# A change to a kernel

A Trainium2 kernel in raw Bass. Each change is traced through the code before it is run; then its result is given, and at the end why.

## The inputs

From the reference program:

~~~python
D_MODEL = 1024
BATCH = 1
SEQ = 256
DEPTH = 2
DEC_BATCH = 8
DEC_SEQ = 16
PAST_LEN = 128
CHUNK = 64
Q_BLOCK = 128
N_EVEN = (DEPTH + 1) // 2
N_ODD = DEPTH // 2
FOX_HEADS = 8
FOX_HD = 64
RET_HEADS = 4
RET_DK = 64
RET_DV = 128
ROPE_BASE = 10000.0
CONV_W = 31
CONV_CH = D_MODEL
N_GROUPS = 4
EXP_PER_GROUP = 8
TOP_K = 2
D_EXPERT = 256
EPS = 1e-6
FOX_W = FOX_HEADS * FOX_HD
RET_QK_W = RET_HEADS * RET_DK
RET_V_W = RET_HEADS * RET_DV
MIX_IN = 3 * FOX_W + FOX_HEADS + 2 * RET_QK_W + 2 * RET_V_W
MIX_OUT = FOX_W + RET_V_W
kernel_name = "hybrid_stream_encoder_step"
F32 = jnp.float32
_drawn_inputs = setup_inputs
def setup_inputs(seed: int = 0) -> dict:
    key = jax.random.key(seed)
    ks = list(jax.random.split(key, 32))
    def nrm(i, shape, scale):
        return scale * jax.random.normal(ks[i], shape, F32)
    return {
        'x_prompt': nrm(0, (BATCH, SEQ, D_MODEL), 1.0),
        'x_sample': nrm(1, (DEC_BATCH, DEC_SEQ, D_MODEL), 1.0),
        'cache_fox_k': nrm(2, (N_EVEN, DEC_BATCH, PAST_LEN, FOX_HEADS, FOX_HD), 1.0),
        'cache_fox_v': nrm(3, (N_EVEN, DEC_BATCH, PAST_LEN, FOX_HEADS, FOX_HD), 1.0),
        'cache_fox_logf': jax.nn.log_sigmoid(2.0 + nrm(4, (N_EVEN, DEC_BATCH, PAST_LEN, FOX_HEADS), 1.0)),
        'state_ret': nrm(5, (N_EVEN, DEC_BATCH, RET_HEADS, RET_DK, RET_DV), 0.5),
        'cache_conv': nrm(6, (N_ODD, DEC_BATCH, CONV_W - 1, CONV_CH), 0.5),
        'norm_mix': 1.0 + nrm(7, (DEPTH, D_MODEL), 0.02),
        'norm_ffn': 1.0 + nrm(8, (DEPTH, D_MODEL), 0.02),
        'w_in_mix': nrm(9, (N_EVEN, D_MODEL, MIX_IN), D_MODEL ** -0.5),
        'b_forget': 2.0 + nrm(10, (N_EVEN, FOX_HEADS), 0.5),
        'fox_q_gain': 1.0 + nrm(11, (N_EVEN, FOX_HD), 0.02),
        'fox_k_gain': 1.0 + nrm(12, (N_EVEN, FOX_HD), 0.02),
        'ret_gn_gain': 1.0 + nrm(13, (N_EVEN, RET_V_W), 0.02),
        'w_out_mix': nrm(14, (N_EVEN, MIX_OUT, D_MODEL), MIX_OUT ** -0.5),
        'w_pw1': nrm(15, (N_ODD, D_MODEL, 2 * CONV_CH), D_MODEL ** -0.5),
        'b_pw1': nrm(16, (N_ODD, 2 * CONV_CH), 0.02),
        'w_dw': nrm(17, (N_ODD, CONV_W, CONV_CH), CONV_W ** -0.5),
        'b_dw': nrm(18, (N_ODD, CONV_CH), 0.02),
        'conv_ln_g': 1.0 + nrm(19, (N_ODD, CONV_CH), 0.02),
        'conv_ln_b': nrm(20, (N_ODD, CONV_CH), 0.02),
        'w_pw2': nrm(21, (N_ODD, CONV_CH, D_MODEL), CONV_CH ** -0.5),
        'w_router_group': nrm(22, (DEPTH, D_MODEL, N_GROUPS), D_MODEL ** -0.5),
        'b_router_group': nrm(23, (DEPTH, N_GROUPS), 0.01),
        'w_router_expert': nrm(24, (DEPTH, D_MODEL, N_GROUPS * EXP_PER_GROUP), D_MODEL ** -0.5),
        'b_router_expert': nrm(25, (DEPTH, N_GROUPS * EXP_PER_GROUP), 0.01),
        'w_exp_gate': nrm(26, (DEPTH, N_GROUPS, EXP_PER_GROUP, D_MODEL, D_EXPERT), D_MODEL ** -0.5),
        'w_exp_up': nrm(27, (DEPTH, N_GROUPS, EXP_PER_GROUP, D_MODEL, D_EXPERT), D_MODEL ** -0.5),
        'w_exp_down': nrm(28, (DEPTH, N_GROUPS, EXP_PER_GROUP, D_EXPERT, D_MODEL), D_EXPERT ** -0.5),
    }
def setup_inputs(seed=0):
    import zlib
    import numpy as np
    out = dict(_drawn_inputs(seed))
    spreads = {}
    factors = {'fox_q_gain': 3.047, 'fox_k_gain': 3.114, 'conv_ln_b': 4.158}
    for name, (base, spread) in spreads.items():
        noise = np.random.default_rng([zlib.crc32(name.encode()), seed]).standard_normal(out[name].shape)
        drawn = base * np.exp(spread * noise) if base else spread * noise
        out[name] = __import__('jax').numpy.asarray(drawn.astype(out[name].dtype))
    for name, factor in factors.items():
        out[name] = (out[name] * factor).astype(out[name].dtype)
    return out
~~~

## The kernel

This version passes the check below. Parts that the changes do not touch are left out, as marked.

~~~python
from contextlib import ExitStack
import numpy as np
import concourse.bass as bass
from concourse import mybir
F32 = mybir.dt.float32
F32R = mybir.dt.float32r
I32 = mybir.dt.int32
ALU = mybir.AluOpType
ACT = mybir.ActivationFunctionType
AXX = mybir.AxisListType.X
P = 128
D = 1024
KD = D // P
NT = 3
TOK = NT * P
SEQ, NS, LS, PAST = 256, 8, 16, 128
FH, FD = 8, 64
RH, RK, RV = 4, 64, 128
MIX = 3 * FH * FD + 2 * RH * RK + 2 * RH * RV
QO, KO, VO = 0, FH * FD, 2 * FH * FD
# ... lines 21 to 24 left out
KEYS = PAST + LS
CONV_W, HIST = 31, 30
NG, EPG, NE, FE = 4, 8, 32, 256
NR = NG + NE
CAP = 64
QUAD = 4
NQ = NE // QUAD
MAXWIN = TOK // CAP
EPS = 1e-6
MIX_LOADS = 6 + NS
# ... lines 35 to 40 stand in the diff
def gammas():
    return 1.0 - 2.0 ** (-5.0 - np.arange(RH, dtype=np.float64))
def layout(parts):
    at, n = {}, 0
    for name, width in parts:
# ... lines 46 to 55 left out
def constants():
# ... lines 57 to 96 left out
    half = (p // RK)[:, None, None]
# ... lines 98 to 102 left out
class InOrder:
    def __init__(self, eng, own):
        self.eng, self.own, self.count, self.open = eng, own, {}, {}
    def do(self, ins, sem=None):
        sem = self.own if sem is None else sem
        n = self.count.get(id(sem), 0) + 1
        self.count[id(sem)] = n
        self.open[id(sem)] = (sem, n)
        ins.then_inc(sem, 1)
    def settle(self):
        for sem, n in self.open.values():
            self.eng.wait_ge(sem, n)
        self.open = {}
    def link(self, ins, sem=None):
        self.do(ins, sem)
        self.settle()
def bc(ap, dim, n):
    shape = list(ap.shape)
    return ap.unsqueeze(dim).to_broadcast(shape[:dim] + [n] + shape[dim:])
def build(nc, a, o):
    with ExitStack() as ctx:
        sems = {}
        def S(name):
            if name not in sems:
                sems[name] = ctx.enter_context(nc.semaphore(name))
            return sems[name]
        class Region:
            def __init__(self, start, end):
                self.n, self.end = start, end
            def __call__(self, name, shape, dt=F32):
                off = self.n
                self.n += (int(np.prod(shape[1:])) * 4 + 31) // 32 * 32
                assert self.n <= self.end, (name, self.n, self.end)
                return nc.alloc_sbuf_tensor_at(name, shape, dt, offset=off)
        limit = nc.sbuf_usable_end // 32 * 32
# ... lines 138 to 143 left out
        slot = [keep(f"slot{i}", [P, UNIT]) for i in range(LO)]
# ... lines 145 to 147 left out
        C = {n: cst[:, x0:x1] for n, (x0, x1) in CONSTS.items()}
        ident = C["ident"]
        rh = Region(hi_at, arena)
        PJ = rh("PJ", [P, NT, MIX])
# ... lines 152 to 162 left out
        MX = rh("MX", [P, 16])
# ... lines 164 to 169 left out
        over = Region(ra.n, limit)
        HN = over("HN", [P, NT, D])
        SQ = over("SQ", [P, NT, FH * FD])
        over = Region(ra.n, limit)
        PN = over("PN", [P, FH, P])
        KTC = ra("KTC", [P, NS, FH, KEYS])
        over = Region(ra.n, limit)
        SS = over("SS", [P, 2, TOK])
        ES = ra("ES", [P, FH * 2, KEYS])
        PT = ra("PT", [P, 2, TOK])
        over = Region(arena, limit)
# ... lines 181 to 198 left out
        rm = Region(arena, limit)
        XHI = rm("XHI", [P, NT, D], F32R)
        XLO = rm("XLO", [P, NT, D], F32R)
        XG = rm("XG", [P, KD, QUAD * CAP])
        G = rm("G", [P, NT * QUAD, CAP], F32R)
        GW = rm("GW", [P, NT * QUAD, CAP])
        GT = rm("GT", [P, 2, TOK], F32R)
        over = Region(rm.n, limit)
# ... lines 207 to 213 stand in the diff
        GATE = rm("GATE", [P, 2])
        HM = rm("HM", [P, KD, TOK])
        WR = rm("WR", [P, KD, NR])
        BR = rm("BR", [P, NR])
        LG = rm("LG", [P, NT, NR])
        OH = rm("OH", [P, NT, NG])
        E4 = rm("E4", [P, NT, NG])
        EQ = rm("EQ", [P, NT, NE])
        SE = rm("SE", [P, NT, NE])
        O1 = rm("O1", [P, NT, NE])
        O2 = rm("O2", [P, NT, NE])
        WG = rm("WG", [P, NT, NE])
# ... lines 226 to 247 stand in the diff
        w_in = a["w_in_mix"].rearrange("l (p k) n -> p (l k) n", k=KD)
        w_out = a["w_out_mix"].rearrange("l (p k) n -> p (l k) n", k=KD)
        w_pw1 = a["w_pw1"].rearrange("l (p k) n -> p (l k) n", k=KD)
        w_pw2 = a["w_pw2"].rearrange("l (k p) n -> p (l k) n", k=KD)
        w_gate = a["w_exp_gate"].rearrange("l g e (p k) f -> (l g e) p (k f)", k=KD)
        w_up = a["w_exp_up"].rearrange("l g e (p k) f -> (l g e) p (k f)", k=KD)
        w_down = a["w_exp_down"].rearrange("l g e (j p) n -> (l g e) p j n", p=P)
# ... lines 255 to 263 left out
        def _(sp):
# ... lines 265 to 271 left out
            for i in range(N_IN):
                if i >= LO:
                    sp.wait_ge(S("proj_done"), i - LO + 1)
                dst, full = unit("a", i)
                sp.dma_start(dst, w_in[:, :, cols(i):cols(i) + UCOL]).then_inc(full, 16)
            for i in range(4):
                sp.wait_ge(S("proj_done"), LO + i + 1)
                src = a["cache_fox_k" if i < 2 else "cache_fox_v"]
                src = src[0, 4 * (i % 2):4 * (i % 2) + 4].rearrange("b p h d -> p b (h d)")
                n = N_IN + i
                sp.dma_start(slot[n % LO][:, :].rearrange("p (b c) -> p b c", b=4), src).then_inc(
                    S(f"a_full{n % LO}"), 16)
            for i in range(4):
                if i < 2:
                    sp.wait_ge(S("proj_done"), N_IN - 1 + i)
                else:
# ... lines 288 to 318 stand in the diff
                elif n < 4:
                    sp.wait_ge(S("cachev_used"), 1)
                elif n < LO:
                    sp.wait_ge(S("wout_done"), n - 3)
# ... lines 323 to 343 stand in the diff
                    sp.dma_start(dst, w_pw1[:, :, c0:c0 + UCOL]).then_inc(full, 16)
# ... lines 345 to 355 stand in the diff
        @block.gpsimd
        def _(pool):
            for dst, src in ((CLF[:, :, :], a["cache_fox_logf"][0].rearrange("b p h -> p b h")),
# ... lines 359 to 362 left out
                pool.dma_start(dst, src).then_inc(S("mix_in"), 16)
# ... lines 364 to 366 left out
            def store(dst, src, sem="stored"):
                pool.dma_start(dst, src).then_inc(S(sem), 16)
# ... lines 369 to 393 left out
            for lay in range(2):
# ... lines 395 to 400 left out
                pool.dma_start(BR[:, NG:NR], row(a["b_router_expert"][lay], NE)).then_inc(S("router_in"), 16)
                if lay == 0:
# ... lines 403 to 409 left out
                    pool.dma_start(WDR[0:CONV_W, :], a["w_dw"][0]).then_inc(S("conv_in"), 16)
                    pool.dma_start(SMR[0:16, :], a["b_pw1"][0].rearrange("(c p) -> c p", p=P)
                                   ).then_inc(S("conv_in"), 16)
                    for i, name in enumerate(("b_dw", "conv_ln_g", "conv_ln_b")):
                        pool.dma_start(SMR[16 + 8 * i:24 + 8 * i, :], a[name][0].rearrange("(c p) -> c p", p=P)
# ... lines 415 to 420 stand in the diff
                        store(o["conv_sample"][0, b, HIST - LS:HIST, :], CS[LS * b:LS * (b + 1), :])
                    pool.wait_ge(S("stored"), 16 * (STATE_STORES + CONV_STORES))
            pool.wait_ge(S("moe_done"), 2)
# ... lines 424 to 430 left out
        def _(pe):
# ... lines 432 to 486 left out
            for i in range(2 * FH):
# ... lines 488 to 490 left out
                for t in range(NT):
                    c0 = (KO if isk else QO) + FD * h
# ... lines 493 to 551 left out
            def sample_out(h):
                pe.wait_ge(S("sT_ready"), h + 1)
                out = PS[:, 6, FD * h:FD * (h + 1)]
                mm(out, PT[:, h % 2, 2 * P:3 * P], PJ[:, 2, VO + FD * h:VO + FD * (h + 1)], start=True, stop=False,
                   skip_group_check=True)
                for par in range(2):
                    for j in range(4):
                        b = 2 * j + par
                        vc = slot[(N_IN + 2 + b // 4) % LO][:, :].rearrange("p (b c) -> p b c", b=4)
                        last = mm(out[32 * j:32 * j + 32, :], PT[:, h % 2, P * par + 32 * j:P * par + 32 * j + 32],
                                  vc[:, b % 4, FD * h:FD * (h + 1)], start=False, stop=par == 1,
                                  skip_group_check=True, tile_position=(0, 32 * j))
                last.then_inc(S("so_done"), 1)
            for h in range(FH + 1):
                if h < FH:
# ... lines 567 to 569 left out
                    for i in range(3):
                        src = PN[:, h, :] if i == 2 else ES[:, 2 * h + i, 0:PAST]
# ... lines 572 to 586 left out
            def ret_scores(h):
                if h >= 2:
                    pe.wait_ge(S("sd_ready"), h - 1)
                for t in range(NT):
                    tt = slice(P * t, P * (t + 1))
# ... lines 592 to 622 left out
                    last = mm(PS[:, 6 + j % 2, RV * h:RV * (h + 1)], KDS[:, h, :, :],
                              VM[:, j, RV * h:RV * (h + 1)], start=True, stop=True)
                last.then_inc(S("sstate_done"), 1)
# ... lines 626 to 632 stand in the diff
                        pe.wait_ge(S("x_mixed"), added + 2 * (u - 1))
# ... lines 634 to 639 stand in the diff
            project_out("a", N_IN + 4, HT, "wout_done", 0)
            def moe(lay, stream, base):
                pe.wait_ge(S("hn_ready"), NT * (2 * lay + 2))
                transpose_stream(NM)
                wait_stream(stream)
                pe.wait_ge(S("router_in"), 64 * (lay + 1))
# ... lines 646 to 650 left out
                pe.wait_ge(S("chosen"), lay + 1)
# ... lines 652 to 659 left out
                def gather(half):
                    for kk in range(4):
                        k = 4 * half + kk
                        out = PS[:, kk // 2, 256 * (kk % 2):256 * (kk % 2) + 256]
                        for t in range(NT):
                            for part, x in enumerate((XHI, XLO)):
                                v = x[:, t, :].rearrange("p (q k) -> p k q", k=KD)[:, k, :]
                                last = mm(out, v, G[:, QUAD * t:QUAD * (t + 1), :], start=t + part == 0,
# ... lines 668 to 726 stand in the diff
                                          y[:, pair, 512 * n:512 * (n + 1)], start=pair + part == 0,
                                          stop=pair + part == 2)
                        last.then_inc(S("sum_done"), 1)
                pe.wait_ge(S("steps_known"), lay + 1)
                n = pe.value_load(NW[0:1, lay:lay + 1], min_val=0, max_val=(MAXWIN - 1) * NQ) + NQ
                pe.wait_ge(S("g_ready"), base + 1)
                gather(0)
                pe.wait_ge(S("xg_ready"), base * 2 + 1)
# ... lines 735 to 747 left out
            for c in range(KD):
                bank = 2 * (c % 2) + (c // 2) % 2
# ... lines 750 to 756 left out
            pe.wait_ge(S("taps_ready"), 2)
# ... lines 758 to 760 left out
            for c in range(KD):
                m, cc = divmod(c, 2)
# ... lines 763 to 798 stand in the diff
            q = InOrder(act, S("act_step"))
            A = nc.scalar.activation
# ... lines 801 to 834 left out
            for g in range(3):
                nb = 3 if g < 2 else 2
                for b in range(3 * g, 3 * g + nb):
                    ins = A(KTC[FD:FD + FH, b, :, :], bc(PS[0:FH, 2 + g, KEYS * (b % 3):KEYS * (b % 3 + 1)], 1, FH),
# ... lines 839 to 843 left out
            def exps(h):
# ... lines 845 to 847 left out
                q.do(A(SS[:, h % 2, P:3 * P], SS[:, h % 2, P:3 * P], ACT.Exp,
                       bias=MX[:, 2 * (h % 2) + 1:2 * (h % 2) + 2],
# ... lines 850 to 893 left out
            def moe(lay, stream, base):
                act.wait_ge(S("x_mixed"), 8 * (lay + 1))
                act.wait_ge(S("stored"), 16 * (STATE_STORES + lay * CONV_STORES))
                norm_stats(2 * lay + 1, NM)
                stream_even(stream - 1, HM)
                act.wait_ge(S("gl_centred"), lay + 1)
                q.link(A(E4[:, :, :], E4[:, :, :], ACT.Exp), S("gl_exp"))
                act.wait_ge(S("d_ready"), lay + 1)
                q.link(A(R8[:, 21:24], R8[:, 18:21], ACT.Exp), S("d_exp"))
                def xg(half):
                    q2 = A(XG[:, 4 * half:4 * half + 4, :].rearrange("p k n -> p (k n)"),
# ... lines 905 to 922 stand in the diff
                    act.wait_ge(S("gathered"), base * 2 + (half + 1))
                    xg(half)
                with act.Fori(base, base + n - 1) as s:
                    step(s, True)
                step(base + n - 1, False)
# ... lines 928 to 932 left out
            q.do(A(SMT[:, :], PS[:, 6, 0:40], ACT.Copy), S("taps_ready"))
            q.do(A(WDT[:, :, :], PS[:, 6, 64:64 + 32 * KD].rearrange("p (c w) -> p c w", c=KD)[:, :, 0:CONV_W],
# ... lines 935 to 942 stand in the diff
            for c in range(KD):
# ... lines 944 to 963 stand in the diff
        @block.vector
        def _(dve):
            q = InOrder(dve, S("dve_step"))
            V = nc.vector
            def tt(out, in0, in1, op, sem=None):
                q.link(V.tensor_tensor(out, in0, in1, op), sem)
            def ts(out, in0, s1, s2, op0, op1=None, sem=None):
                if op1 is None:
                    q.link(V.tensor_scalar(out, in0, s1, None, op0), sem)
                else:
                    q.link(V.tensor_scalar(out, in0, s1, s2, op0, op1), sem)
            def red(out, in_, op, sem=None, negate=None):
                q.link(V.tensor_reduce(out=out, in_=in_, axis=AXX, op=op, negate=negate), sem)
# ... lines 977 to 994 left out
            for i, (c0, gain) in enumerate(((QO, GQ), (KO, GK))):
# ... lines 996 to 999 left out
                src = PJ[:, :, c0:c0 + FH * FD]
# ... lines 1001 to 1152 left out
            def add_projection(done, base_):
                for u in range(4):
                    dve.wait_ge(S(done), base_ + u + 1)
                    b0 = 2 * (u % 2)
                    xa, xb = X[:, 0:2, UCOL * u:UCOL * (u + 1)], X[:, 2, UCOL * u:UCOL * (u + 1)]
                    q.do(V.tensor_tensor(xa, xa, PS[:, b0, :].rearrange("p (t n) -> p t n", t=2), ALU.add), S("x_mixed"))
                    q.do(V.tensor_tensor(xb, xb, PS[:, b0 + 1, 0:UCOL], ALU.add), S("x_mixed"))
                q.settle()
# ... lines 1161 to 1173 left out
            def moe(lay, stream, base):
# ... lines 1175 to 1212 left out
                for w in range(MAXWIN):
                    for t in range(NT):
# ... lines 1215 to 1218 left out
                        q.do(V.tensor_copy(dst, WG[:, t, :].rearrange("p (q e) -> p q e", e=QUAD)))
                q.settle()
                ts(R8[:, 34:39], C["iota"][:, 1:MAXWIN], float(CAP), None, ALU.mult)
                ts(R8[:, 34:39], R8[:, 34:39], R8[:, 33:34], None, ALU.is_lt)
                red(R8[:, 39:40], R8[:, 34:39], ALU.add)
# ... lines 1224 to 1230 stand in the diff
                    V.tensor_tensor(G[:, :, :], bc(C["iota"], 1, NT * QUAD),
                                    bc(SV[:, bass.ds(s, 1), :].rearrange("p o n -> p (o n)"), 2, CAP),
                                    ALU.is_equal).then_inc(S("g_ready"), 1)
                def weighted(s):
                    dve.wait_ge(S("g_ready"), base + s + 1)
                    V.tensor_tensor(GW[:, :, :], G[:, :, :].bitcast(F32),
                                    bc(WV[:, bass.ds(s, 1), :].rearrange("p o n -> p (o n)"), 2, CAP),
                                    ALU.mult).then_inc(S("gw_ready"), 1)
                def step(s, more):
# ... lines 1240 to 1248 stand in the diff
                        dve.wait_ge(S("gathered"), g * 2 + 2)
                        dve.wait_ge(S("gw_ready"), g + 1)
                        onehot(s + 1)
                    for pair in range(2):
                        dve.wait_ge(S("gw_tr"), g * 2 + (pair + 1))
                        V.tensor_scalar(GT[:, pair, :], PS[:, 6 + pair, 0:TOK], 0.0, None,
                                        ALU.is_gt).then_inc(S("gt_ready"), 1)
                        V.tensor_reduce(out=GATE[:, pair:pair + 1], in_=PS[:, 6 + pair, 0:TOK], axis=AXX,
                                        op=ALU.add).then_inc(S("gt_ready"), 1)
                    hidden(1)
                    if more:
                        weighted(s + 1)
                    for pair in range(2):
                        dve.wait_ge(S("yh_ready"), g * 2 + (pair + 1))
                        dve.wait_ge(S("gt_ready"), g * 4 + (2 * pair + 2))
                        V.scalar_tensor_tensor(YL[:, pair, :], PS[:, 4:6, :].rearrange("p a n -> p (a n)"),
                                               GATE[:, pair:pair + 1], YH[:, pair, :].bitcast(F32), ALU.mult,
                                               ALU.subtract).then_inc(S("yl_ready"), 1)
                    for i in range(2 * NT):
                        t, h = divmod(i, 2)
                        dve.wait_ge(S("sum_done"), g * 6 + (i + 1))
                        v = X[:, t, 512 * h:512 * (h + 1)]
                        V.tensor_tensor(v, v, PS[:, 6 + i % 2, :], ALU.add).then_inc(S("x_added"), 1)
                dve.wait_ge(S("steps_known"), lay + 1)
                onehot(0)
                weighted(0)
                with dve.Fori(0, n - 1) as s:
                    step(s, True)
                step(n - 1, False)
                dve.wait_ge(S("x_added"), (base + n) * 6 + 6)
                q.link(V.tensor_copy(stat[:, 14:15], C["eps"]), S("moe_done"))
# ... lines 1280 to 1326 stand in the diff
          "w_pw1", "b_pw1", "w_dw", "b_dw", "conv_ln_g", "conv_ln_b", "w_pw2", "w_router_group", "b_router_group",
          "w_router_expert", "b_router_expert", "w_exp_gate", "w_exp_up", "w_exp_down"]
OUTPUTS = [("y_prompt", (1, SEQ, D)), ("y_sample", (NS, LS, D)), ("fox_k_prompt", (1, 1, SEQ, FH, FD)),
           ("fox_v_prompt", (1, 1, SEQ, FH, FD)), ("fox_logf_prompt", (1, 1, SEQ, FH)),
# ... lines 1331 to 1340 left out
    arrays.update(cst=cst, rcst=rcst, head=head)
# ... lines 1342 to 1346 left out
~~~

## The check

Each version is built for the chip and then run in the instruction-level simulator with its race detector on. The run must end, and the outputs must be finite and agree with the reference within bounds. A version can fail by a data race, a semaphore race, a deadlock, NaN or inf, wrong values, a read of memory that it has not written, or a refusal by the build. The simulator fills memory that was never written with NaN and refuses most reads of bytes that still belong to an earlier tile.

## Change 1, to the kernel above

~~~diff
--- before.py
+++ after.py
@@ -35,6 +35,9 @@
 STATE_STORES = 1 + NS
 CONV_STORES = 1 + NS
 NEG = -1e30
+NBLK = TOK // LS
+PBLK = SEQ // LS
+POOL_TAPS = 6
 UNIT = 2048
 LO, HI = 6, 12
 UCOL = 256
@@ -207,7 +210,8 @@
         NM = over("NM", [P, NT, D])
         YH = rm("YH", [P, 2, D], F32R)
         YL = rm("YL", [P, 2, D], F32R)
-        SG = rm("SG", [P, 2, 2, 2 * CAP])
+        SG = rm("SG", [P, 2, FE])
+        HT2 = rm("hid_by_token", [P, 2, FE])
         HID = rm("HID", [P, 2, 2, 2, CAP])
         SV = rm("SV", [P, MAXWIN * NQ, NT * QUAD])
         WV = rm("WV", [P, MAXWIN * NQ, NT * QUAD])
@@ -226,22 +230,28 @@
         SL = rm("SL", [P, NT, NE])
         R8 = rm("R8", [P, 48])
         rc = Region(arena, limit)
+        over = Region(rc.n, limit)
+        YS = over("YS", [P, KD, TOK])
         HC = rc("HC", [P, KD, TOK])
-        WID = HIST + SEQ + NS * (HIST + LS)
-        U = rc("U", [P, KD, WID])
+        U = rc("U", [P, KD, NBLK, HIST + LS])
         over = Region(rc.n, limit)
         NC = over("NC", [P, NT, D])
         YC = rc("YC", [P, KD, TOK])
-        YS = rc("YS", [P, KD, TOK])
+        YD = rc("YD", [P, TOK])
+        YP = rc("YP", [P, 2, TOK])
+        YT = rc("YT", [P, TOK])
         SGC = rc("SGC", [P, 2, TOK])
+        over = Region(rc.n, limit)
+        UN = over("UN", [P, KD, P])
         CC = rc("CC", [P, 2, D])
         WDR = rc("WDR", [P, D])
         WDT = rc("WDT", [P, KD, CONV_W])
         SMR = rc("SMR", [P, P])
         SMT = rc("SMT", [P, 40])
+        over = Region(rc.n, limit)
+        VR = over("VR", [P, TOK])
         CS = rc("CS", [P, D])
         CP = rc("CP", [P, D])
-        VR = rc("VR", [P, TOK])
         PS = nc.alloc_psum_tensor("PS", [P, 8, 512], F32)
         xp = a["x_prompt"].rearrange("b (t p) d -> p (b t) d", p=P)
         xs = a["x_sample"].rearrange("b l d -> (b l) d")
@@ -288,31 +298,27 @@
                     sp.wait_ge(S("cachek_tr"), 4 * (i - 1))
                 dst, full = unit("a", N_IN + 4 + i)
                 sp.dma_start(dst, w_out[:, :, UCOL * i:UCOL * i + UCOL]).then_inc(full, 16)
-            def expert_loads(lay, q, before):
-                for pair in range(2):
-                    for e in range(2):
-                        for half in range(2):
-                            n = 6 * pair + 2 * e + half
-                            before(n)
-                            src = (w_gate, w_up)[half][bass.ds(q * QUAD + (lay * NE + 2 * pair + e), 1)]
-                            sp.dma_start(slot[n][:, :], src.rearrange("o p n -> p (o n)")).then_inc(
-                                S(f"gu_full{2 * pair + e}"), 16)
-                    for e in range(2):
-                        n = 6 * pair + 4 + e
-                        before(n)
-                        src = w_down[bass.ds(q * QUAD + (lay * NE + 2 * pair + e), 1)]
+            def expert_loads(lay, q, before, order=range(HI)):
+                for n in order:
+                    before(n)
+                    if n < 8:
+                        e = n // 2
+                        src = (w_gate, w_up)[n % 2][bass.ds(q * QUAD + (lay * NE + e), 1)]
+                        sp.dma_start(slot[n][:, :], src.rearrange("o p n -> p (o n)")).then_inc(
+                            S(f"gu_full{e}"), 16)
+                    else:
+                        e = n - 8
+                        src = w_down[bass.ds(q * QUAD + (lay * NE + e), 1)]
                         sp.dma_start(slot[n][:, :].rearrange("p (j n) -> p j n", j=2),
-                                     src.rearrange("o p j n -> p (o j) n")).then_inc(
-                            S(f"d_full{2 * pair + e}"), 16)
+                                     src.rearrange("o p j n -> p (o j) n")).then_inc(S(f"d_full{e}"), 16)
+            def used(n, s):
+                if n < 8:
+                    sp.wait_ge(S("gu_done"), s * 2 + (n // 4 - 1))
+                else:
+                    sp.wait_ge(S("d_done"), s * 2 + (n // 10 - 1))
             def expert_loop(lay, base, n):
                 with sp.Fori(base + 1, base + n) as s:
-                    def before(j):
-                        pair, k = divmod(j, 6)
-                        if k < 4:
-                            sp.wait_ge(S(f"gu_done"), s * 4 + (2 * pair + k // 2 - 3))
-                        else:
-                            sp.wait_ge(S(f"d_done"), s * 4 + (2 * pair + k - 4 - 3))
-                    expert_loads(lay, s % NQ, before)
+                    expert_loads(lay, s % NQ, lambda j: used(j, s))
             def first_a(n):
                 if n < 2:
                     sp.wait_ge(S("wout_done"), 3 + n)
@@ -323,21 +329,15 @@
                 else:
                     sp.wait_ge(S("tr_done"), 2 * KD)
                     sp.wait_ge(S("mix_stored"), 16 * 5)
-            expert_loads(0, 0, first_a)
+            expert_loads(0, 0, first_a, (2, 3, 6, 7, 8, 9, 10, 11, 4, 5, 0, 1))
             sp.wait_ge(S("steps_known"), 1)
             n0 = sp.value_load(NW[0:1, 0:1], min_val=0, max_val=(MAXWIN - 1) * NQ) + NQ
             expert_loop(0, 0, n0)
-            def after_moe(j):
-                pair, k = divmod(j, 6)
-                if k < 4:
-                    sp.wait_ge(S("gu_done"), n0 * 4 + (2 * pair + k // 2 - 3))
-                else:
-                    sp.wait_ge(S("d_done"), n0 * 4 + (2 * pair + k - 4 - 3))
             for i in range(12):
                 if i < LO:
-                    after_moe(i)
+                    used(i, n0)
                 else:
-                    sp.wait_ge(S("pw_done"), i - LO + 1)
+                    sp.wait_ge(S("glu_done"), 2 * ((i - LO) // 2) + 2)
                 dst, full = unit("c", i)
                 if i < 8:
                     c0 = D * (i % 2) + UCOL * (i // 2)
@@ -345,11 +345,13 @@
                 else:
                     sp.dma_start(dst, w_pw2[:, :, UCOL * (i - 8):UCOL * (i - 7)]).then_inc(full, 16)
             def first_c(n):
-                if n < LO:
-                    sp.wait_ge(S("pw_done"), LO + n + 1)
+                if n < 2:
+                    sp.wait_ge(S("glu_done"), KD)
+                elif n < LO:
+                    sp.wait_ge(S("pw_done"), n - 1)
                 else:
-                    after_moe(n)
-            expert_loads(1, 0, first_c)
+                    used(n, n0)
+            expert_loads(1, 0, first_c, (6, 7, 8, 9, 10, 11, 0, 1, 2, 3, 4, 5))
             sp.wait_ge(S("steps_known"), 2)
             n1 = sp.value_load(NW[0:1, 1:2], min_val=0, max_val=(MAXWIN - 1) * NQ) + NQ
             expert_loop(1, n0, n1)
@@ -415,6 +417,20 @@
                                        ).then_inc(S("conv_in"), 16)
                     pool.wait_ge(S("hn_ready"), 3 * NT)
                     pool.dma_start(gb[:, :], row(a["norm_ffn"][1], D)).then_inc(S("gain_in"), 16)
+                    pool.wait_ge(S("taps_ready"), 2)
+                    for c in range(KD):
+                        pool.wait_ge(S("uhist_ready"), c + 1)
+                        if c >= 2:
+                            pool.wait_ge(S("y_conv"), c - 1)
+                        acc, part = (v.rearrange("p (b l) -> p b l", l=LS) for v in (YP[:, c % 2, :], YT[:, :]))
+                        for w in range(POOL_TAPS):
+                            if w or c:
+                                pool.wait_ge(S("pool_tap"), c * POOL_TAPS + w)
+                            nc.gpsimd.tensor_scalar(part if w else acc, U[:, c, :, w:w + LS], WDT[:, c, w:w + 1], None,
+                                                    ALU.mult).then_inc(S("pool_tap" if w == 0 else "pool_part"), 1)
+                            if w:
+                                pool.wait_ge(S("pool_part"), c * (POOL_TAPS - 1) + w)
+                                nc.gpsimd.tensor_tensor(acc, acc, part, ALU.add).then_inc(S("pool_tap"), 1)
                     pool.wait_ge(S("ctok_ready"), 2)
                     store(o["conv_prompt"][0, 0], CP[0:HIST, :])
                     for b in range(NS):
@@ -626,7 +642,7 @@
             pe.wait_ge(S("mix_ready"), 1)
             transpose_stream(PJ)
             wait_stream(2)
-            def project_out(seg, first, lhs, done, added):
+            def project_out(seg, first, lhs, done, added, parts=None):
                 for u in range(4):
                     full(seg, first + u)
                     if u >= 2:
@@ -634,6 +650,8 @@
                     w = dense(first + u)
                     for t in range(NT):
                         for k in range(KD):
+                            if parts and u == t == 0:
+                                pe.wait_ge(S(parts), k + 1)
                             last = mm(PS[:, 2 * (u % 2) + t // 2, UCOL * (t % 2):UCOL * (t % 2) + UCOL],
                                       lhs[:, k, P * t:P * (t + 1)], w[:, k, :], start=k == 0, stop=k == KD - 1)
                     last.then_inc(S(done), 1)
@@ -668,59 +686,65 @@
                                           stop=t + part == NT)
                     last.then_inc(S("gathered"), 1)
                 def gate_up(pair):
+                    for gu in range(2):
+                        for k in range(KD):
+                            for e in range(2):
+                                w = slot[4 * pair + 2 * e + gu][:, :].rearrange("p (k f) -> p k f", k=KD)
+                                last = mm(PS[CAP * e:CAP * (e + 1), 2 + pair, FE * gu:FE * (gu + 1)],
+                                          XG[:, k, CAP * (2 * pair + e):CAP * (2 * pair + e + 1)], w[:, k, :],
+                                          start=k == 0, stop=k == KD - 1, skip_group_check=True)
+                    last.then_inc(S("gu_done"), 1)
+                def hidden_transposed(pair, g):
+                    pe.wait_ge(S("hid_ready"), g * 2 + (pair + 1))
+                    for j in range(2):
+                        last = nc.tensor.transpose(PS[:, 2 + pair, P * j:P * (j + 1)], HT2[:, pair, P * j:P * (j + 1)],
+                                                   ident)
+                    last.then_inc(S("hid_tr"), 1)
+                def down(pair, g):
+                    pe.wait_ge(S("hidT_ready"), g * 2 + (pair + 3))
+                    pe.wait_ge(S("yl_ready"), g * 2 + (pair + 2))
                     for e in range(2):
-                        for gu in range(2):
-                            w = slot[6 * pair + 2 * e + gu][:, :].rearrange("p (k f) -> p k f", k=KD)
-                            for ft in range(2):
-                                c0 = CAP * (4 * gu + 2 * e + ft)
-                                for k in range(KD):
-                                    last = mm(PS[:, 2 + pair, c0:c0 + CAP], w[:, k, P * ft:P * (ft + 1)],
-                                              XG[:, k, CAP * (2 * pair + e):CAP * (2 * pair + e + 1)],
-                                              start=k == 0, stop=k == KD - 1)
-                        last.then_inc(S("gu_done"), 1)
-                def down(pair, s):
+                        pe.wait_ge(S(f"d_full{2 * pair + e}"), (g + 1) * 16)
+                    for n in range(2):
+                        for j in range(2):
+                            for e in range(2):
+                                w = slot[8 + 2 * pair + e][:, :].rearrange("p (j n) -> p j n", j=2)
+                                last = mm(PS[CAP * e:CAP * (e + 1), 4 + n, :], HID[:, pair, j, e, :],
+                                          w[:, j, 512 * n:512 * (n + 1)], start=j == 0, stop=j == 1,
+                                          skip_group_check=True)
+                    last.then_inc(S("d_done"), 1)
+                def step(g, more):
+                    pe.wait_ge(S("xg_ready"), (g + 1) * 2)
+                    pe.wait_ge(S("hidT_ready"), g * 2 + 1)
                     for e in range(2):
-                        pe.wait_ge(S(f"d_full{2 * pair + e}"), (s + 1) * 16)
-                        w = slot[6 * pair + 4 + e][:, :].rearrange("p (j n) -> p j n", j=2)
-                        for n in range(2):
-                            for j in range(2):
-                                last = mm(PS[CAP * e:CAP * (e + 1), 4 + n, :], HID[:, pair, e, j, :],
-                                          w[:, j, 512 * n:512 * (n + 1)], start=j == 0, stop=j == 1)
-                        last.then_inc(S("d_done"), 1)
-                def step(s, more):
-                    pe.wait_ge(S("xg_ready"), (s + 1) * 2)
-                    pe.wait_ge(S("hid_ready"), s * 2 + 1)
-                    for e in range(2):
-                        pe.wait_ge(S(f"gu_full{e}"), (s + 1) * 32)
+                        pe.wait_ge(S(f"gu_full{e}"), (g + 1) * 32)
                     gate_up(0)
-                    pe.wait_ge(S("gw_ready"), s + 1)
-                    pe.wait_ge(S("x_added"), s * 6 + 6)
+                    pe.wait_ge(S("gw_ready"), g + 1)
+                    pe.wait_ge(S("x_added"), g * 6 + 6)
                     for pair in range(2):
                         for t in range(NT):
                             last = nc.tensor.transpose(PS[:, 6 + pair, P * t:P * (t + 1)],
                                                        GW[:, QUAD * t + 2 * pair:QUAD * t + 2 * pair + 2, :], ident)
                         last.then_inc(S("gw_tr"), 1)
-                    pe.wait_ge(S("hid_ready"), s * 2 + 2)
+                    pe.wait_ge(S("hidT_ready"), g * 2 + 2)
                     for e in range(2, 4):
-                        pe.wait_ge(S(f"gu_full{e}"), (s + 1) * 32)
+                        pe.wait_ge(S(f"gu_full{e}"), (g + 1) * 32)
                     gate_up(1)
-                    pe.wait_ge(S("hid_ready"), s * 2 + 3)
-                    pe.wait_ge(S("yl_ready"), s * 2 + 2)
-                    down(0, s)
+                    hidden_transposed(0, g)
                     if more:
-                        pe.wait_ge(S("g_ready"), s + 2)
+                        pe.wait_ge(S("g_ready"), g + 2)
                         gather(0)
-                    pe.wait_ge(S("hid_ready"), s * 2 + 4)
-                    pe.wait_ge(S("yl_ready"), s * 2 + 3)
-                    down(1, s)
+                    down(0, g)
+                    hidden_transposed(1, g)
                     if more:
-                        pe.wait_ge(S("xg_ready"), s * 2 + 3)
+                        pe.wait_ge(S("xg_ready"), g * 2 + 3)
                         gather(1)
-                    pe.wait_ge(S("gt_ready"), s * 4 + 4)
-                    pe.wait_ge(S("yl_ready"), s * 2 + 4)
+                    down(1, g)
+                    pe.wait_ge(S("gt_ready"), g * 4 + 4)
+                    pe.wait_ge(S("yl_ready"), g * 2 + 4)
                     for i in range(2 * NT):
                         t, n = divmod(i, 2)
-                        pe.wait_ge(S("x_added"), s * 6 + i + 5)
+                        pe.wait_ge(S("x_added"), g * 6 + i + 5)
                         for pair in range(2):
                             for part, y in enumerate((YH, YL)):
                                 last = mm(PS[:, 6 + i % 2, :], GT[:, pair, P * t:P * (t + 1)],
@@ -763,36 +787,32 @@
                 if cc == 0:
                     full("c", 2 * m)
                     full("c", 2 * m + 1)
-                if c >= 2:
-                    pe.wait_ge(S("u_ready"), c - 1)
+                if c >= 4:
+                    pe.wait_ge(S("u_ready"), c - 3)
                 for g in range(2):
                     w = dense(2 * m + g)
                     for k in range(KD):
-                        last = mm(PS[:, 2 * (c % 2) + g, 0:TOK], w[:, k, P * cc:P * (cc + 1)], HC[:, k, :],
+                        last = mm(PS[:, 2 * (c % 4) + g, 0:TOK], w[:, k, P * cc:P * (cc + 1)], HC[:, k, :],
                                   start=k == 0, stop=k == KD - 1)
-                    if g == 0 and cc == 1:
-                        last.then_inc(S("pw_done"), 1)
                     if g == 1:
                         last.then_inc(S("glu_done"), 1)
-                        if cc == 1:
-                            nc.tensor.transpose(PS[0:32, 7, 0:32], ident[0:32, 0:32], ident[0:32, 0:32]
-                                                ).then_inc(S("pw_done"), 1)
+            pe.wait_ge(S("uhist_ready"), KD)
             pe.wait_ge(S("unew_ready"), KD)
             for c in range(KD):
-                nc.tensor.transpose(PS[0:HIST, c // 4, P * (c % 4):P * (c % 4 + 1)], U[:, c, SEQ:SEQ + HIST], ident)
-                last = nc.tensor.transpose(PS[:, 2 + c // 4, P * (c % 4):P * (c % 4 + 1)], YS[:, c, 0:P], ident)
+                nc.tensor.transpose(PS[0:HIST, c // 4, P * (c % 4):P * (c % 4 + 1)], U[:, c, PBLK - 1, LS:LS + HIST],
+                                    ident)
+                last = nc.tensor.transpose(PS[:, 2 + c // 4, P * (c % 4):P * (c % 4 + 1)], UN[:, c, :], ident)
             last.then_inc(S("ctok_tr"), 1)
             for c in range(KD):
                 pe.wait_ge(S("y_conv"), c + 1)
                 last = mm(PS[:, 6, 0:TOK], C["onesd"], YC[:, c, :], start=c == 0, stop=c == KD - 1)
             last.then_inc(S("mean_done"), 1)
-            pe.wait_ge(S("ysq_ready"), 1)
             for c in range(KD):
+                pe.wait_ge(S("ysq_ready"), c + 1)
                 last = mm(PS[:, 7, 0:TOK], C["onesd"], YS[:, c, :], start=c == 0, stop=c == KD - 1)
             last.then_inc(S("var_done"), 1)
-            pe.wait_ge(S("z_ready"), KD)
             pe.wait_ge(S("ctok_ready"), 2)
-            project_out("c", 8, YC, "pw_done", 8)
+            project_out("c", 8, YC, "pw_done", 8, "z_ready")
             moe(1, 5, steps0)
         @block.scalar
         def _(act):
@@ -905,18 +925,27 @@
                            PS[:, 0:2, :].rearrange("p a n -> p (a n)"), ACT.Copy)
                     q2.then_inc(S("xg_ready"), 1)
                 def step(s, more):
+                    def hidden_out(pair):
+                        act.wait_ge(S("hid_tr"), s * 2 + (pair + 1))
+                        A(HID[:, pair, :, :, :].rearrange("p j e n -> p (j e n)"), PS[:, 2 + pair, 0:FE], ACT.Copy
+                          ).then_inc(S("hidT_ready"), 1)
                     for pair in range(2):
-                        act.wait_ge(S("gu_done"), s * 4 + (2 * pair + 2))
-                        A(SG[:, pair, :, :].rearrange("p e n -> p (e n)"), PS[:, 2 + pair, 0:4 * CAP],
-                          ACT.Silu).then_inc(S("silu_ready"), 1)
+                        act.wait_ge(S("gu_done"), s * 2 + (pair + 1))
+                        A(SG[:, pair, :], PS[:, 2 + pair, 0:FE], ACT.Silu).then_inc(S("silu_ready"), 1)
+                    hidden_out(0)
                     for pair in range(2):
-                        act.wait_ge(S("d_done"), s * 4 + (2 * pair + 2))
+                        if pair == 0 and more:
+                            act.wait_ge(S("gathered"), s * 2 + 3)
+                            xg(0)
+                        act.wait_ge(S("d_done"), s * 2 + (pair + 1))
                         act.wait_ge(S("gt_ready"), s * 4 + (2 * pair + 2))
                         A(YH[:, pair, :], PS[:, 4:6, :].rearrange("p a n -> p (a n)"), ACT.Copy,
                           scale=GATE[:, pair:pair + 1]).then_inc(S("yh_ready"), 1)
-                        if more:
-                            act.wait_ge(S("gathered"), s * 2 + (3 + pair))
-                            xg(pair)
+                        if pair == 0:
+                            hidden_out(1)
+                            if more:
+                                act.wait_ge(S("gathered"), s * 2 + 4)
+                                xg(1)
                 act.wait_ge(S("steps_known"), lay + 1)
                 n = act.value_load(NW[0:1, lay:lay + 1], min_val=0, max_val=(MAXWIN - 1) * NQ) + NQ
                 for half in range(2):
@@ -935,8 +964,7 @@
                    ACT.Copy), S("taps_ready"))
             for c in range(KD):
                 act.wait_ge(S("hist_tr"), c + 1)
-                v = U[:, c, HIST + SEQ:WID].rearrange("p (b w) -> p b w", b=NS)[:, :, 0:HIST]
-                q.do(A(v, PS[:, 2 * (c % 2) + (c // 2) % 2, 0:240].rearrange("p (b w) -> p b w", b=NS), ACT.Copy),
+                q.do(A(U[:, c, PBLK:, 0:HIST], PS[:, 2 * (c % 2) + (c // 2) % 2, 0:240].rearrange("p (b w) -> p b w", b=NS), ACT.Copy),
                      S("hist_ready"))
             stream_even(3, HC)
             q.settle()
@@ -944,20 +972,24 @@
                 act.wait_ge(S("glu_done"), c + 1)
                 if c >= 2:
                     act.wait_ge(S("u_ready"), c - 1)
-                q.do(A(SGC[:, c % 2, :], PS[:, 2 * (c % 2) + 1, 0:TOK], ACT.Sigmoid, bias=SMT[:, 8 + c:9 + c]),
+                q.do(A(SGC[:, c % 2, :], PS[:, 2 * (c % 4) + 1, 0:TOK], ACT.Sigmoid, bias=SMT[:, 8 + c:9 + c]),
                      S("sig_ready"))
                 act.wait_ge(S("u_ready"), c + 1)
-                v = U[:, c, HIST + SEQ:WID].rearrange("p (b w) -> p b w", b=NS)[:, :, HIST:]
-                q.do(A(YS[:, c, 0:P].rearrange("p (b l) -> p b l", b=NS), v, ACT.Copy), S("unew_ready"))
+                q.do(A(U[:, c, 1:PBLK, HIST - LS:HIST], U[:, c, 0:PBLK - 1, HIST:], ACT.Copy))
+                q.do(A(U[:, c, 2:PBLK, 0:HIST - LS], U[:, c, 0:PBLK - 2, 2 * LS:], ACT.Copy),
+                     S("uhist_ready"))
+                q.do(A(UN[:, c, :].rearrange("p (b l) -> p b l", b=NS), U[:, c, PBLK:, HIST:], ACT.Copy),
+                     S("unew_ready"))
             act.wait_ge(S("ctok_tr"), 1)
             q.do(A(CP[0:HIST, :], PS[0:HIST, 0:2, :].rearrange("p a n -> p (a n)"), ACT.Copy), S("ctok_ready"))
             q.do(A(CS[:, :], PS[:, 2:4, :].rearrange("p a n -> p (a n)"), ACT.Copy), S("ctok_ready"))
-            act.wait_ge(S("yc_centred"), 1)
-            q.do(A(YS[:, :, :], YC[:, :, :], ACT.Square), S("ysq_ready"))
+            for c in range(KD):
+                act.wait_ge(S("yc_centred"), c + 1)
+                q.do(A(YS[:, c, :], YC[:, c, :], ACT.Square), S("ysq_ready"))
             act.wait_ge(S("var_done"), 1)
             q.link(A(VR[:, :], PS[:, 7, 0:TOK], ACT.Sqrt, bias=C["eps"]), S("cstd_ready"))
-            act.wait_ge(S("yc_normed"), 1)
             for c in range(KD):
+                act.wait_ge(S("yc_normed"), c + 1)
                 q.do(A(YC[:, c, :], YC[:, c, :], ACT.Silu, scale=SMT[:, 24 + c:25 + c], bias=SMT[:, 32 + c:33 + c]),
                      S("z_ready"))
             moe(1, 5, steps0)
@@ -1224,7 +1256,7 @@
                 ts(NW[:, lay:lay + 1], R8[:, 39:40], float(NQ), None, ALU.mult, sem=S("steps_known"))
                 n = dve.value_load(NW[0:1, lay:lay + 1], min_val=0, max_val=(MAXWIN - 1) * NQ) + NQ
                 if lay == 0:
-                    dve.sem_inc(S("hid_ready"), 2)
+                    dve.sem_inc(S("hidT_ready"), 2)
                     dve.sem_inc(S("yl_ready"), 2)
                     dve.sem_inc(S("x_added"), 6)
                 def onehot(s):
@@ -1240,9 +1272,7 @@
                     g = base + s
                     def hidden(pair):
                         dve.wait_ge(S("silu_ready"), g * 2 + (pair + 1))
-                        V.tensor_tensor(HID[:, pair, :, :, :].rearrange("p e j n -> p (e j n)"),
-                                        PS[:, 2 + pair, 4 * CAP:8 * CAP],
-                                        SG[:, pair, :, :].rearrange("p e n -> p (e n)"),
+                        V.tensor_tensor(HT2[:, pair, :], PS[:, 2 + pair, FE:2 * FE], SG[:, pair, :],
                                         ALU.mult).then_inc(S("hid_ready"), 1)
                     hidden(0)
                     if more:
@@ -1280,47 +1310,54 @@
                 return n
             steps0 = moe(0, 3, 0)
             norm_apply(2, NC)
-            q.link(V.memset(U[:, :, 0:HIST], 0.0))
+            q.do(V.memset(U[:, :, 0, 0:HIST], 0.0))
+            q.link(V.memset(U[:, :, 1, 0:HIST - LS], 0.0))
             stream_odd(3, HC)
             dve.wait_ge(S("hist_ready"), KD)
             dve.wait_ge(S("taps_ready"), 2)
+            def blocks(x):
+                return x.rearrange("p (b l) -> p b l", l=LS)
+            def gated(c):
+                dve.wait_ge(S("sig_ready"), c + 1)
+                q.do(V.scalar_tensor_tensor(U[:, c, :, HIST:], blocks(PS[:, 2 * (c % 4), 0:TOK]), SMT[:, c:c + 1],
+                                            blocks(SGC[:, c % 2, :]), ALU.add, ALU.mult), S("u_ready"))
+            gated(0)
             for c in range(KD):
-                dve.wait_ge(S("sig_ready"), c + 1)
-                u_p = U[:, c, 0:HIST + SEQ]
-                u_s = U[:, c, HIST + SEQ:WID].rearrange("p (b w) -> p b w", b=NS)
-                pa = PS[:, 2 * (c % 2), 0:TOK]
-                q.do(V.scalar_tensor_tensor(u_p[:, HIST:], pa[:, 0:SEQ], SMT[:, c:c + 1], SGC[:, c % 2, 0:SEQ],
-                                            ALU.add, ALU.mult))
-                q.do(V.scalar_tensor_tensor(u_s[:, :, HIST:], pa[:, SEQ:TOK].rearrange("p (b l) -> p b l", b=NS),
-                                            SMT[:, c:c + 1], SGC[:, c % 2, SEQ:TOK].rearrange("p (b l) -> p b l", b=NS),
-                                            ALU.add, ALU.mult), S("u_ready"))
+                if c + 1 < KD:
+                    gated(c + 1)
+                dve.wait_ge(S("uhist_ready"), c + 1)
+                accs, sides = (blocks(YC[:, c, :]), blocks(YD[:, :])), (S("conv_a"), S("conv_b"))
+                for w in range(POOL_TAPS, CONV_W):
+                    n = w - POOL_TAPS
+                    acc, side = accs[n % 2], sides[n % 2]
+                    if side is sides[1] and n < 2 and c:
+                        dve.wait_ge(S("conv_sum"), c)
+                    if n >= 2:
+                        dve.wait_ge(side, q.count[id(side)])
+                    src, tap = U[:, c, :, w:w + LS], WDT[:, c, w:w + 1]
+                    if n == 0:
+                        ins = V.tensor_scalar(acc, src, tap, SMT[:, 16 + c:17 + c], ALU.mult, ALU.add)
+                    elif n == 1:
+                        ins = V.tensor_scalar(acc, src, tap, None, ALU.mult)
+                    else:
+                        ins = V.scalar_tensor_tensor(acc, src, tap, acc, ALU.mult, ALU.add)
+                    q.do(ins, side)
                 q.settle()
-                bank = 4 + c % 2
-                accp = PS[:, bank, 0:SEQ]
-                accs = PS[:, bank, SEQ:TOK].rearrange("p (b l) -> p b l", b=NS)
-                yp = YC[:, c, 0:SEQ]
-                ys = YC[:, c, SEQ:TOK].rearrange("p (b l) -> p b l", b=NS)
-                for w in range(CONV_W):
-                    last = w == CONV_W - 1
-                    tap = WDT[:, c, w:w + 1]
-                    for part, (src, acc, y) in enumerate(((u_p[:, w:w + SEQ], accp, yp), (u_s[:, :, w:w + LS], accs, ys))):
-                        sem = S("y_conv") if last and part else S("conv_p" if part == 0 else "conv_s")
-                        if w:
-                            prev = S("conv_p" if part == 0 else "conv_s")
-                            dve.wait_ge(prev, q.count[id(prev)])
-                        if w == 0:
-                            ins = V.tensor_scalar(acc, src, tap, SMT[:, 16 + c:17 + c], ALU.mult, ALU.add)
-                        else:
-                            ins = V.scalar_tensor_tensor(y if last else acc, src, tap, acc, ALU.mult, ALU.add)
-                        q.do(ins, sem)
+                q.link(V.tensor_tensor(YC[:, c, :], YC[:, c, :], YD[:, :], ALU.add), S("conv_sum"))
+                dve.wait_ge(S("pool_tap"), (c + 1) * POOL_TAPS)
+                q.do(V.tensor_tensor(YC[:, c, :], YC[:, c, :], YP[:, c % 2, :], ALU.add), S("y_conv"))
             q.settle()
             dve.wait_ge(S("mean_done"), 1)
-            tt(YC[:, :, :], YC[:, :, :], bc(PS[:, 6, 0:TOK], 1, KD), ALU.subtract, S("yc_centred"))
+            for c in range(KD):
+                q.do(V.tensor_tensor(YC[:, c, :], YC[:, c, :], PS[:, 6, 0:TOK], ALU.subtract), S("yc_centred"))
+            q.settle()
             dve.wait_ge(S("cstd_ready"), 1)
             q.link(V.reciprocal(VR[:, :], VR[:, :]))
-            dve.wait_ge(S("ysq_ready"), 1)
-            tt(YC[:, :, :], YC[:, :, :], bc(VR[:, :], 1, KD), ALU.mult, S("yc_normed"))
-            add_projection("pw_done", 8)
+            dve.wait_ge(S("ysq_ready"), KD)
+            for c in range(KD):
+                q.do(V.tensor_tensor(YC[:, c, :], YC[:, c, :], VR[:, :], ALU.mult), S("yc_normed"))
+            q.settle()
+            add_projection("pw_done", 0)
             moe(1, 5, steps0)
 INPUTS = ["x_prompt", "x_sample", "cache_fox_k", "cache_fox_v", "cache_fox_logf", "state_ret", "cache_conv",
           "norm_mix", "norm_ffn", "w_in_mix", "b_forget", "fox_q_gain", "fox_k_gain", "ret_gn_gain", "w_out_mix",
~~~

### Trace

1. Hunks in order.
- Constants: `NBLK`=24, `PBLK`=16, `POOL_TAPS`=6.
- `SG` is reshaped at the same size. `HT2` is new, 2048 B. `YS` is laid over `HC`, `U` becomes [P,8,24,46], `YD`, `YP` and `YT` are new, `UN` is laid over `CC`, and `VR` over `CS`.
- SP: slots 0-7 now hold gate/up and 8-11 hold down. `used` replaces `after_moe`, there are new load orders, and reuse waits on `glu_done` or `pw_done`.
- GpSimd: six taps per channel into `YP` through `YT`, semaphores `pool_tap` and `pool_part`, ahead of the stores.
- PE: `project_out` gains `parts`; gate/up are token-major; `hid_tr`; the down order; conv banks 2*(c%4).
- ACT: `HID` evacuation, `xg` order, halo copies, per-channel squares.
- DVE: `HT2`, two accumulation chains, per-channel normalisation.

2. SP counts. `gu_done` and `d_done` now rise twice per step. For step s, `used` asks for 2s-1 at n=0..3 and 8,9, and for 2s at n=4..7 and 10,11. At s=1 these are 1 and 2: pair 0, then pair 1 of step 0. At the last step the form is unchanged. Each `gu_full{e}` gets 32 per step and the PE waits (g+1)*32. These agree.

3. First loads, layer 0. The out-projection units sit in slots 4,5,0,1; `first_a` gives 4→`wout_done` 1, 5→2, 0→3, 1→4. The permuted order changes only which wait comes first, and none of those waits depends on an expert load.

4. Conv weights. Unit 6 replaces unit 0 after `glu_done` 2, which is c=0 and 1, hence m=0. Unit 8 enters slot 2 after 4, and unit 11 enters slot 5 after 6. Layer 1: slots 0,1 (units 6,7) wait `glu_done` 8; slots 2..5 wait `pw_done` 1..4. `pw_done` now rises only in `project_out`, so `add_projection("pw_done", 0)` matches.

5. MoE on PE. Gate/up: output partitions 64e..64e+63, `XG` stationary with 64 columns, moving width 256, bank 2+pair. Two halves of 256 fill one bank. The start flags for gate and up in one quadrant follow each other; gate is complete when up starts, so clearing its bits harms nothing. The up group's first write overwrites its own columns. The two experts lie in different quadrants.

6. Hidden path. DVE writes `HT2`, the PE transposes it into bank 2+pair columns 0:256, and `hid_ready` shows SG and PSUM already read. ACT copies to `HID[:, pair]` as (j,e,n); the transpose of block j gives partition f and columns 64e+n, which `HID[:, pair, j, e, :]` reads. `hidT_ready` starts at 2: step 0 waits 1 and 2 for gate/up, then 3 and 4 for down. The waits for 3 and 4 each match one ACT increment.

7. Could the ACT order deadlock? ACT does hidden_out(0), waits `gathered` 2s+3, copies xg(0), waits `d_done` 2s+1, writes YH, then hidden_out(1). PE does hidden_transposed(0), gather(0), down(0), hidden_transposed(1), and gather(1) after `xg_ready` 2s+3. That value comes from xg(0), so progress is possible. down(1) waits `yl_ready` 2g+3, which is pair 0 of this step after YH. `hidden(1)` on DVE stands before `yh_ready`. No cycle appears.

8. `U` contents. Block b needs 30 earlier tokens: columns 14:30 from block b-1 columns 30:46, and columns 0:14 from block b-2 columns 32:46. Block 0 gets zeros in 0:30 and block 1 in 0:14. Blocks 16..23 get the cache history. At b=15 the sources are blocks 14 and 13. The prompt's last 30 tokens are block 15 columns 16:46, which `LS:LS + HIST` reads. Values are right.

9. GpSimd taps. c=0: w=0 writes `YP` with `pool_tap` 1; w=1 waits 1, `pool_part` 1, the add makes 2; after w=5 it is 6. At c=1 `pool_part` is awaited at 5+w, and at c=7 the last tap is 48, matching DVE's (c+1)*6. Reuse of `YP` waits `y_conv` c-1. All operands are in SBUF.

10. DVE chains. 25 taps alternate between YC and YD. At c>0 the first YD write waits `conv_sum` c. `settle` precedes the sum, and the sum is linked before `YP` is added. `gated(c+1)` writes a different channel and uses the other SGC half.

11. PSUM in the conv. c=4 reuses banks 0,1 after `u_ready` 1; c=7 reuses 6,7 after 4. The token transposes into banks 0..3 wait `unew_ready` 8, which follows every gate read. The mean in bank 6 comes after that.

12. Overlays. `YS` on `HC`: the first square waits `yc_centred`, which follows `mean_done`, and the PE issues that after all readers of HC. `UN` on `CC`: ACT has already waited `hist_tr` up to 8, so the transposes out of CC are finished.

13. `VR` on `CS`: `over = Region(rc.n, limit)` comes directly before `CS = rc("CS", ...)`, so VR occupies the first 1536 B per partition of CS. CS is read by eight DMAs, `store(o["conv_sample"]...)`, issued by the pool after `ctok_ready` 2; their completion is `stored`. ACT writes `A(VR[:, :], PS[:, 7, 0:TOK], ACT.Sqrt...)` after `act.wait_ge(S("var_done"), 1)`. Does that chain include `stored`? `var_done` follows `ysq_ready`, that follows `yc_centred`, that follows `mean_done`, and that follows `y_conv` with `pool_tap`. The stores are issued after the last `pool_tap`, and nobody on the chain waits for them. ACT's next `stored` wait of 16*(STATE_STORES+CONV_STORES) is inside `moe(1, ...)`, after the Sqrt. Thus the Sqrt, and DVE's `reciprocal(VR, VR)`, are unordered against DMA reads of CS columns 0:384. As the Trainium skill's DMA page says, only the full completion count tells that a DMA has finished; even having issued it would not be enough, and issue is not ordered here either.

14. Space. The conv region comes to 91264 B against about 84544 B before. The arena's start is in omitted lines, so the total cannot be formed.

15. Weighing: expert rotation, halo and tap counts hold. The unguarded reuse of CS by VR is present on every schedule as a missing order, though in time the stores might finish first. A space refusal is possible but cannot be shown. The forecast is a data race between the conv_sample stores and the write of VR.

Verdict before the run: it fails with a data race (chance of passing: 13 in 100).

### Result

The version failed with a data race.

~~~text
RaceCondition: Single-core race (core 0)
WRITE(VR_150) without proper synchronization with prior op READ(CS_151) that updates stored to 176, but this WRITE only waited on stored >= 144. The prior op is SDMA packets on SWDGE queue 0 (qPoolDynamic) engines 0,1,2,3,4,5,6,7,8,9,10,11,12,13,14,15 (#47 on engine 0).
Prior Instruction I-684 :  PL DMACopy out=[dt.float32@out_conv_sample_set+14336:[[1024, 16], [1, 1024]]] in=[dt.float32@CS_151_set:[[1024, 16], [1, 1024]]] queue=qPoolDynamic mode=Copy oob_is_err=True cce_op=AluOpType.bypass single_packet=False ant_dge_precooked=False  update:S[stored]+=16
Current Instruction I-3670 : ACT Activation wait:S[var_done]>=1 out=[dt.float32@VR_150_set:[[384, 128], [1, 384]]] in=[dt.float32@PS_set+3584:[[4096, 128], [1, 384]], dt.float32@cst_50_set+1674:[[1675, 128], [1, 1]], 1, 0] func=ActivationFunctionType.Sqrt  update:S[cstd_ready]++1
~~~

## Trying a fix

Step 13 found this fault: `VR_150` shares bytes with `CS_151`; I-3670's write had waited only on `stored` >= 144, while I-684's read raises it to 176. VR needs bytes whose users finish before `var_done`. `YD` qualifies through `conv_sum` and `y_conv`, without extra space or waits.

~~~diff
--- before.py
+++ after.py
@@ -238,4 +238,6 @@
         NC = over("NC", [P, NT, D])
         YC = rc("YC", [P, KD, TOK])
+        over = Region(rc.n, limit)
+        VR = over("VR", [P, TOK])
         YD = rc("YD", [P, TOK])
         YP = rc("YP", [P, 2, TOK])
@@ -249,6 +251,4 @@
         SMR = rc("SMR", [P, P])
         SMT = rc("SMT", [P, 40])
-        over = Region(rc.n, limit)
-        VR = over("VR", [P, TOK])
         CS = rc("CS", [P, D])
         CP = rc("CP", [P, D])
~~~

DVE waits for the last `conv_sum` before it raises `y_conv` to 8; `mean_done`, `yc_centred`, `ysq_ready` and `var_done` carry that order to the Sqrt. The conv region stays at 91264 bytes. In layer 1 those bytes become `SG` and `HT2`, after `x_mixed`. The remaining risk is a later fault hidden by this one: `WR` now falls on `WDT`, and the pool's wait before that load is in left-out lines. A pass is likely. Chance of passing: 85 in 100.

The patched version passed the check.

The pass confirms that `VR` on `YD` leaves no race that the check finds; the patched version was not run on a chip. The patch cures the fault and adds no wait. It gives up the overlap with `CS` alone, and the region stays at 91264 bytes. A wait of ACT for `stored` at 16*(STATE_STORES + CONV_STORES) = 288 before the Sqrt would order the write after the stores too; that form was not run. The doubt over `WR` on `WDT` rested on left-out lines; the run reported nothing there, and no run tested that placement alone.

## Why change 1 failed

Bytes that a DMA store still reads are free for a compute writer only once it is ordered after the store's completion. Here no wait on the way to the Sqrt covers the `conv_sample` stores.

Before the change `VR = rc("VR", [P, TOK])` stood after `CP` with bytes of its own, which protected the same instructions.

On a chip the stores could carry square roots or reciprocals into `conv_sample` (not run).

The trace in hindsight. Step 13 decided it, and its account of the missing order holds. Step 14 left the space total open because the arena's start is not printed; the failing build reached the simulator, and the patched version, with the same region total, passed, so that doubt is settled for both. The pass supports the verdicts of steps 2 to 12 as far as the simulator checks; it settles nothing about a chip. The trace named no certain second fault, and the run of the patched version showed none.

To carry over. When a change overlays a buffer on one that DMA stores read, follow the new writer's waits back to those stores' completion count; a chain that stops at compute semaphores does not free the bytes.
